# A change to a kernel

A Trainium2 kernel in raw Bass. Each change is traced through the code before it is run; then its result is given, and at the end why.

## The inputs

From the reference program:

~~~python
D_MODEL = 2048
BATCH = 1
SEQ = 512
DEPTH = 2
CHUNK = 64
EPS = 1e-6
NUM_BUCKETS = 32
MAX_DISTANCE = 1024
N_ATTN_HEADS = 16
A_HEADS = N_ATTN_HEADS
A_KV_HEADS = 4
A_HEAD_DIM = D_MODEL // 32
A_WIDTH = A_HEADS * A_HEAD_DIM
A_KV_WIDTH = A_KV_HEADS * A_HEAD_DIM
A_WINDOW = 128
B_HEADS = 4
B_QK_DIM = D_MODEL // 16
B_V_DIM = D_MODEL // 8
B_QK_WIDTH = B_HEADS * B_QK_DIM
B_V_WIDTH = B_HEADS * B_V_DIM
B_CONV = 4
C_HEADS = N_ATTN_HEADS
C_HEAD_DIM = D_MODEL // 16
C_WIDTH = C_HEADS * C_HEAD_DIM
C_LATENT = D_MODEL // 4
C_IDX_HEADS = 8
C_IDX_DIM = D_MODEL // 32
C_TOPK_MAX = 256
C_QUERY_BLOCK = 128
EVEN_WIDTHS = (A_WIDTH, A_KV_WIDTH, A_KV_WIDTH, A_WIDTH,
               B_QK_WIDTH, B_QK_WIDTH, B_V_WIDTH, B_HEADS, B_HEADS, B_V_WIDTH, B_V_WIDTH)
EVEN_IN = sum(EVEN_WIDTHS)
EVEN_OUT = A_WIDTH + B_V_WIDTH
ODD_WIDTHS = (C_WIDTH, C_LATENT, C_IDX_HEADS * C_IDX_DIM, C_IDX_DIM, C_IDX_HEADS, C_WIDTH)
ODD_IN = sum(ODD_WIDTHS)
def setup_inputs(seed: int = 0) -> dict:
    key = jax.random.key(seed)
    ks = jax.random.split(key, 24)
    ne = (DEPTH + 1) // 2
    no = DEPTH // 2
    f32 = jnp.float32
    def nrm(k, shape, scale):
        return jax.random.normal(k, shape, f32) * scale
    def gain(k, shape):
        return 1.0 + 0.02 * jax.random.normal(k, shape, f32)
    return {
        'x': nrm(ks[0], (BATCH, SEQ, D_MODEL), 1.0),
        'rel_bias': nrm(ks[1], (NUM_BUCKETS, N_ATTN_HEADS), 0.3),
        'norm_even': gain(ks[2], (ne, D_MODEL)),
        'w_in_even': nrm(ks[3], (ne, D_MODEL, EVEN_IN), D_MODEL ** -0.5),
        'a_q_norm': gain(ks[4], (ne, A_HEAD_DIM)),
        'a_k_norm': gain(ks[5], (ne, A_HEAD_DIM)),
        'a_sinks': nrm(ks[6], (ne, A_HEADS), 0.5),
        'b_conv_w': nrm(ks[7], (ne, B_CONV, 2 * B_QK_WIDTH), B_CONV ** -0.5),
        'b_conv_b': nrm(ks[8], (ne, 2 * B_QK_WIDTH), 0.02),
        'b_i_bias': nrm(ks[9], (ne, B_HEADS), 0.1),
        'b_f_bias': jnp.linspace(3.0, 6.0, B_HEADS, dtype=f32)[None, :] + nrm(ks[10], (ne, B_HEADS), 0.1),
        'b_out_norm': gain(ks[11], (ne, B_V_WIDTH)),
        'w_out_even': nrm(ks[12], (ne, EVEN_OUT, D_MODEL), EVEN_OUT ** -0.5),
        'norm_odd': gain(ks[13], (no, D_MODEL)),
        'w_in_odd': nrm(ks[14], (no, D_MODEL, ODD_IN), D_MODEL ** -0.5),
        'c_kv_norm': gain(ks[15], (no, C_LATENT)),
        'c_w_uk': nrm(ks[16], (no, C_LATENT, C_HEAD_DIM), C_LATENT ** -0.5),
        'c_w_uv': nrm(ks[17], (no, C_HEADS, C_LATENT, C_HEAD_DIM), C_LATENT ** -0.5),
        'c_q_norm': gain(ks[18], (no, C_HEAD_DIM)),
        'c_k_norm': gain(ks[19], (no, C_HEAD_DIM)),
        'w_out_odd': nrm(ks[20], (no, C_WIDTH, D_MODEL), C_WIDTH ** -0.5),
    }
def setup_inputs(seed=0):
    import zlib
    import numpy as np
    out = dict(_drawn_inputs(seed))
    spreads = {}
    factors = {'norm_even': 4.534,
     'a_q_norm': 8.0,
     'a_k_norm': 8.0,
     'a_sinks': 8.0,
     'b_conv_b': 8.0,
     'b_i_bias': 200.0,
     'b_out_norm': 7.924,
     'norm_odd': 4.739,
     'c_kv_norm': 8.0,
     'c_q_norm': 8.0,
     'c_k_norm': 8.0}
    for name, (base, spread) in spreads.items():
        noise = np.random.default_rng([zlib.crc32(name.encode()), seed]).standard_normal(out[name].shape)
        drawn = base * np.exp(spread * noise) if base else spread * noise
        out[name] = __import__('jax').numpy.asarray(drawn.astype(out[name].dtype))
    for name, factor in factors.items():
        out[name] = (out[name] * factor).astype(out[name].dtype)
    return out
~~~

## The kernel

This version passes the check below. Parts that the changes do not touch are left out, as marked.

~~~python
from contextlib import ExitStack
import numpy as np
import concourse.bass as bass
from concourse import mybir
F32 = mybir.dt.float32
F32R = mybir.dt.float32r
BF16 = mybir.dt.bfloat16
BYTES = {F32: 4, F32R: 4, BF16: 2}
ALU = mybir.AluOpType
ACT = mybir.ActivationFunctionType
AX = mybir.AxisListType.X
P = 128
D = 2048
T = 512
KT = D // P
TT = T // P
# ... lines 17 to 22 stand in the diff
FUTURE = -1e38
A_DIM, A_PAIRS, A_KV = 64, 8, 4
M_HEADS, M_QK, M_V = 4, 128, 256
C_HEADS, C_DIM, C_LAT, C_IH, C_ID, TOPK = 16, 128, 512, 8, 64, 128
# ... lines 27 to 31 left out
E0 = M0 + 8 * M_HEADS
IKW = E0 + KT
IQ0 = IKW + 1
# ... lines 35 to 38 left out
F0 = O0 + 2 * C_HEADS
# ... lines 40 to 57 left out
NREL = 640
NBUCKET = 32
class Panel:
    def __init__(self, base, j=0, per=0):
        self.n = base + per * j
        self.slot = base % 2
        self.fills = base // 2 + (per // 2) * j + 1
        self.primed = not isinstance(self.n, int) or self.n >= 2
class OwnSteps:
    def __init__(self, eng, sem):
        self.eng, self.sem, self.base, self.k = eng, sem, 0, 0
    def mark(self, ins):
        ins.then_inc(self.sem, 1)
        self.k += 1
    def settle(self):
        self.eng.wait_ge(self.sem, self.base + self.k)
    def link(self, ins):
        self.mark(ins)
        self.settle()
# ... lines 77 to 84 left out
        self.even = even
# ... lines 86 to 99 left out
EVEN, ODD = Unit(True), Unit(False)
def trunk_program(nc, panels, xT, cols_in, const_src, onehot_in, rel_in, wuk_src, outT):
# ... lines 102 to 110 left out
    def zone(start):
        at = [start]
        def place(name, shape, dt=F32):
            size = int(np.prod(shape[1:])) * BYTES[dt]
            t = nc.alloc_sbuf_tensor_at(name, shape, dt, offset=at[0])
            at[0] += -(-size // 32) * 32
            assert at[0] <= nc.sbuf_usable_end, (name, at[0])
            return t
        place.at = at
        return place
# ... lines 121 to 130 left out
    kgain = fixed("kgain", [P, 2])
    nsink = fixed("nsink", [P, 8 * A_PAIRS])
    epsc = fixed("epsc", [P, 1])
# ... lines 134 to 138 left out
    esink = fixed("esink", [P, 8])
    rinv = fixed("rinv", [P, 8])
    iwt = fixed("iwt", [P, TT, C_IH])
# ... lines 142 to 161 stand in the diff
    acol = za("acol", [P, 16])
# ... lines 163 to 171 stand in the diff
    sqx = zone(region)("sqx", [P, 4, T])
    zs = zone(s_at)
    kf = [zs(f"kf{i}", [P, T]) for i in range(2)]
    vf = [zs(f"vf{i}", [P, T]) for i in range(2)]
    ksq = [zs(f"ksq{i}", [P, T]) for i in range(2)]
    krt = zs("krt", [P, T])
    kn = zs("kn", [P, T])
    zs = zone(s_at)
    gi, gf, gu, gb, ga, g1 = (zs(f"g_{x}", [4, T]) for x in "ifuba1")
    zm = zone(region)
    cx = zm("cx", [P, 3 + T])
    cy = zm("cy", [P, T])
# ... lines 184 to 190 stand in the diff
    tho = [zm(f"tho{i}", [P, T]) for i in range(2)]
    G = [zm(f"G{i}", [P, T]) for i in range(2)]
    em = zm("em", [P, T])
    E = zm("E", [P, 1280])
# ... lines 195 to 201 left out
    V = zo("V", [P, TT, C_HEADS * C_DIM])
    kk = zo("kk", [P, T])
    q_c = zo("q_c", [P, T])
    zf_c = zo("zf_c", [P, T])
    s_o = zo.at[0]
# ... lines 207 to 209 left out
    os_c = zo("os_c", [P, T])
    bias_c = zo("bias_c", [P, 1280])
    sq_c = PT_c[:, 0:T]
    mask_c = zo("mask_c", [P, 1280], BF16)
    th_c = os_c
    zq = zone(s_o)
    kfc = zq("kfc", [P, T])
    ksqc = zq("ksqc", [P, T])
# ... lines 218 to 230 stand in the diff
    latf = zx("latf", [P, LT, T])
    sc = zx("sc", [P, 1152])
    wuk = zx("wuk", [P, LT, C_DIM])
    assert zx.at[0] <= xs_at + 4 * KT * T
# ... lines 235 to 240 left out
    SC_AT = {1: 0, 2: 256, 3: 640}
    EOFF = [0, 512, 896, 1152]
# ... lines 243 to 248 left out
    with ExitStack() as ctx:
        B = [ctx.enter_context(nc.psum_tensor(f"B{i}", [P, T], F32)) for i in range(8)]
        def sem(name):
# ... lines 252 to 260 stand in the diff
        (sq_ok, qss_mm, rtq_ok, lg_mm, bias_in, negm_ok, sk_ok, p_ok, pt_mm, pt_ok, pv_mm, os_ok, oT_mm, cat_ok,
         th_ok) = map(sem, ("sq_ok qss_mm rtq_ok lg_mm bias_in negm_ok sk_ok p_ok pt_mm pt_ok pv_mm os_ok oT_mm "
                            "cat_ok th_ok").split())
        (m_par, m_conv, m_cth, m_qk, m_bc, m_st, m_T, m_E, m_sel, m_P, m_vT, m_vA, m_gth, m_num, m_h, m_hsq, m_ss,
         m_rtk, m_cat, m_em) = map(sem, ("m_par m_conv m_cth m_qk m_bc m_st m_T m_E m_sel m_P m_vT m_vA m_gth m_num m_h "
                                   "m_hsq m_ss m_rtk m_cat m_em").split())
        res_in = [sem("res_in0"), sem("res_in1")]
        x1_out = sem("x1_out")
        y_out = [sem("y_out0"), sem("y_out1")]
        (iw_mm, iw_ok, isc_mm, rl_ok, rl_used, rl_used3, lsq_ok, lss_mm, lrt_ok, lat_ok, lath_ok, latl_ok, ck_mm,
         cksq_ok, ckss_mm, ckrt_ok, kk_ok, mask_ok, x1_ss, wuk_in) = map(sem, (
# ... lines 272 to 274 left out
        taken8 = [sem(f"taken8_{r}") for r in range(UNROLL)]
        dve_own, act_own, pool_own = sem("dve_own"), sem("act_own"), sem("pool_own")
        def u_of(u, j):
            return j if u.even else A_PAIRS + j
# ... lines 279 to 282 left out
        def _(sp):
            def load(pn):
                if pn.primed:
                    sp.wait_ge(lo_done, pn.n - 1)
                sp.dma_start(raw[pn.slot][:, :, :].rearrange("p k c -> p (k c)"),
# ... lines 288 to 297 stand in the diff
                load(Panel(1, i, 2))
        @block.gpsimd
        def _(pool):
            own = OwnSteps(pool, pool_own)
            pool.memset(epsc[:, :], EPS).then_inc(setup, 1)
# ... lines 303 to 307 left out
            pool.tensor_tensor(ss4[:, :, :], ss4[:, :, :], sq4[:, :, :], ALU.add).then_inc(x_sqp, 1)
            pool.dma_start(once[:, :], onehot_in).then_inc(tab_in, 16)
            pool.dma_start(rel_sb[:, :], rel_in).then_inc(tab_in, 16)
# ... lines 311 to 321 left out
            def mask_bias_a(unit):
                pool.wait_ge(bias_in, 16 * unit)
                pool.tensor_tensor(bias_a[:, :, :], bias_a[:, :, :], wm[:, :].unsqueeze(1).to_broadcast([P, 2, 256]),
                                   ALU.add).then_inc(bias_ok, 1)
# ... lines 326 to 331 left out
            with pool.Fori(1, M_HEADS + 1) as made:
                pool.wait_ge(cat_ok, A_PAIRS)
                pool.wait_ge(m_E, made)
                for s in range(TT):
                    blk = E[:, EOFF[s]:EOFF[s] + P]
                    last = pool.affine_select(out=blk, in_=blk, pattern=[[1, P]], compare_op=ALU.is_ge, fill=0.0,
# ... lines 338 to 345 stand in the diff
            def load_res(src, m, s):
                pool.dma_start(res[s][:, :], src[bass.ds(m, 1), :, :].rearrange("a p n -> p (a n)"))\
                    .then_inc(res_in[s], 16)
# ... lines 349 to 352 left out
            def even_out(i, last=False):
                for s in range(2):
                    m = 2 * i + s
                    pool.wait_ge(evac_done, E0 + m + 1)
# ... lines 357 to 362 left out
                    add = pool.tensor_tensor(ssum[:, :], ssum[:, :], ptmp[:, :], ALU.add)
# ... lines 364 to 382 left out
            dst = sc[:, SC_AT[t]:SC_AT[t] + T]
# ... lines 384 to 421 left out
        def _(pe):
            def mm(out, lhsT, rhs, start=True, stop=True):
                return nc.tensor.matmul(out, lhsT, rhs, start=start, stop=stop)
# ... lines 425 to 430 left out
            def main_panel(pn, conv=None, between=None, tiles=range(KT)):
                if tiles[0] == 0:
                    pe.wait_ge(lo_done, pn.n + 1)
                    if pn.primed:
                        pe.wait_ge(evac_done, pn.n - 1)
                acc, w1, w2 = B[pn.slot], wh[pn.slot], wl[pn.slot]
                for k in tiles:
                    if between and k in between:
                        between[k]()
                    if conv is not None:
                        wait_tile(conv, k)
                    mm(acc[:, :], w1[:, k, :], hh[:, k, :], k == 0, False)
                    mm(acc[:, :], w1[:, k, :], hl[:, k, :], False, False)
                    last = mm(acc[:, :], w2[:, k, :], hh[:, k, :], False, k == KT - 1)
                if tiles[-1] == KT - 1:
                    last.then_inc(mm_done, 1)
            def transpose4(bank, src, rows_=P):
                for t in range(TT):
                    last = nc.tensor.transpose(bank[:, t * P:t * P + rows_], src[:, t * P:(t + 1) * P],
# ... lines 450 to 469 stand in the diff
                pe.wait_ge(p_ok, u_of(u, j) + 1)
                n = len(u.pv)
                for i, (b, s, _) in enumerate(u.pv):
                    last = nc.tensor.transpose(B[2 + i // 4][:, (i % 4) * P:(i % 4 + 1) * P], S[:, s:s + P], ident)
                    if i % 4 == 3 or i == n - 1:
                        last.then_inc(pt_mm, 1)
            def weighted_values(u, j):
                PT, n = PT_a if u.even else PT_c, len(u.pv)
                for i, (b, _, vt) in enumerate(u.pv):
                    if i % 4 == 0:
                        pe.wait_ge(pt_ok, pt_of(u, j) + i // 4 + 1)
                    if u.even:
                        rhs = vA[:, vt, bass.ds((j // 2) * A_DIM, A_DIM)]
                    else:
                        rhs = V[:, vt, bass.ds(j * C_DIM, C_DIM)]
                    last = mm(B[6][:, b * u.ow:(b + 1) * u.ow], PT[:, i * P:(i + 1) * P], rhs,
                              i == 0 or u.pv[i - 1][0] != b, i == n - 1 or u.pv[i + 1][0] != b)
                last.then_inc(pv_mm, 1)
            def rest_of_unit(u, j):
                return {0: lambda: transpose_weights(u, j), 6: lambda: weighted_values(u, j),
                        12: lambda: outputs(u, j)}
# ... lines 491 to 507 stand in the diff
                    main_panel(Panel(3))
                if p == 0:
                    pe.wait_ge(tab_sb, 1)
                pe.wait_ge(ksq_ok, p + 1)
                mm(B[2 + p][:, :], block1, ksq[p][:, :]).then_inc(kss_mm, 1)
# ... lines 513 to 534 left out
            def head(h, first=False):
# ... lines 536 to 568 left out
                def head_squares():
                    pe.wait_ge(m_hsq, h + 1)
                    for v in range(2):
                        last = mm(B[5][:, :], ones, Tm[:, v * T:(v + 1) * T], v == 0, v == 1)
                    last.then_inc(m_ss, 1)
                main_panel(pn[7], between={2: head_squares})
# ... lines 575 to 581 stand in the diff
                main_panel(Panel(E0 + 1, i, 2))
            main_panel(Panel(IKW), conv=2)
            pe.wait_ge(x1_ss, 1)
            mm(B[7][:, :], ones, ssum[:, :]).then_inc(ss_mm, 1)
            main_panel(Panel(IKW + 1))
            main_panel(Panel(IKW + 2))
            pe.wait_ge(evac_done, IKW + 1)
            pe.wait_ge(ss_rt, 2)
            for t in range(TT):
                last = nc.tensor.transpose(B[7][:, C_IH * t:C_IH * (t + 1)], iwf[:, t * P:(t + 1) * P],
                                           ident[0:C_IH, 0:C_IH])
            last.then_inc(iw_mm, 1)
            main_panel(Panel(IKW + 3))
            main_panel(Panel(IKW + 4))
# ... lines 596 to 608 stand in the diff
                                                    11: lambda: index_scores(c + 1, 1)})
            main_panel(Panel(CKV + 3))
            pe.wait_ge(lsq_ok, LT)
# ... lines 612 to 620 left out
            for g in range(4):
# ... lines 622 to 634 left out
                for t in range(TT):
                    if (g, t) == (1, 3):
                        pe.wait_ge(ckrt_ok, 1)
                    dst = B[4 * (g % 2) + t][:, :]
                    tok = slice(t * P, (t + 1) * P)
# ... lines 640 to 644 left out
            main_panel(Panel(O0 + 1))
            pe.wait_ge(evac_done, O0 + 1)
            pe.wait_ge(kk_ok, 1)
# ... lines 648 to 656 stand in the diff
                main_panel(Panel(F0 + 1, i, 2))
        @block.scalar
        def _(act):
            own = OwnSteps(act, act_own)
            A = nc.scalar.activation
            def split_hi(pn):
                act.wait_ge(raw_in[pn.slot], 16 * pn.fills)
                if pn.primed:
                    act.wait_ge(mm_done, pn.n - 1)
                A(wh[pn.slot][:, :, :], raw[pn.slot][:, :, :], ACT.Copy).then_inc(hi_done, 1)
            def act_hi(k, gain=None):
                A(hh[:, k, :], xs[:, k, :], ACT.Copy, scale=col(gain + k) if gain is not None else 1.0)\
                    .then_inc(h_hi, 1)
            def after_q(u, j, first=False, lookahead=True):
                pn = Panel(A0 if u.even else O0, j, 2)
                act.wait_ge(mm_done, pn.n + 1)
                if not first:
                    move_blocks(u, j - 1)
# ... lines 675 to 682 stand in the diff
            def move_blocks(u, j):
                PT = PT_a if u.even else PT_c
                for i in range(u.banks):
                    act.wait_ge(pt_mm, pt_of(u, j) + i + 1)
                    w = min(T, P * len(u.pv) - i * T)
                    A(PT[:, i * T:i * T + w], B[2 + i][:, 0:w], ACT.Copy).then_inc(pt_ok, 1)
            def after_z(u, j, last=False):
                base = (A0 if u.even else O0) + 1
                S, zf, th = (S_a, zf_a, th_a) if u.even else (S_c, zf_c, th_c)
                n = 8 if u.even else 4
                act.wait_ge(qss_mm, u_of(u, j) + 1)
                A(rtq[:, 0:n], B[6][:, 0:n], ACT.Sqrt, bias=epsc[:, :], scale=u.inv_dim).then_inc(rtq_ok, 1)
# ... lines 695 to 703 stand in the diff
                for b, t, h, w, _, _, s in u.blocks:
                    ins = A(S[:, s:s + w], S[:, s:s + w], ACT.Exp, bias=negm[:, b:b + 1],
                            accum_out=sums[:, b:b + 1])
                if u.even:
                    act.wait_ge(sk_ok, j + 1)
                    ins = A(esink[:, :], sink_arg[:, :], ACT.Exp)
# ... lines 710 to 729 stand in the diff
                A(ksq[p][:, :], kf[p][:, :], ACT.Square).then_inc(ksq_ok, 1)
            for p in range(2):
                split_hi(Panel(4 + p))
                act.wait_ge(kss_mm, p + 1)
                if p:
                    act.wait_ge(kd_ok, 1)
                A(krt[:, :], B[2 + p][:, :], ACT.Sqrt, bias=epsc[:, :], scale=1.0 / A_DIM).then_inc(krt_ok, 1)
# ... lines 737 to 742 stand in the diff
            own.link(A(gu[:, :], gu[:, :], ACT.Exp, scale=-1.0))
            A(gu[:, :], gu[:, :], ACT.Ln, bias=ones[0:4, 0:1]).then_inc(gate_u, 1)
            after_q(EVEN, 0, first=True)
            act.wait_ge(acol_mm, 1)
            A(acol[:, :].rearrange("p (h t) -> p t h", t=TT), B[7][:, 0:16].rearrange("p (t h) -> p t h", t=TT),
              ACT.Copy).then_inc(acol_ok, 1)
# ... lines 749 to 752 left out
            def head(h, first=False, last=False):
# ... lines 754 to 767 left out
                for s in range(TT):
                    c = slice(EOFF[s], EOFF[s] + T - s * P)
                    ins = A(E[:, c], Tm[:, c], ACT.Exp, scale=-1.0)
# ... lines 771 to 781 left out
                A(tho[1][:, :], ogf[:, :], ACT.Tanh, scale=0.5).then_inc(m_gth, 1)
                act.wait_ge(m_h, h + 1)
                for v in range(2):
                    ins = A(Tm[:, v * T:(v + 1) * T], hn[v][:, :], ACT.Square)
                ins.then_inc(m_hsq, 1)
                ahead(6)
                act.wait_ge(evac_done, pn[6].n + 1)
                A(m_th[:, :], ogf[:, :], ACT.Tanh, scale=0.5).then_inc(m_gth, 1)
                act.wait_ge(m_ss, h + 1)
                A(em[:, :], B[5][:, :], ACT.Sqrt, bias=epsc[:, :], scale=1.0 / M_V).then_inc(m_rtk, 1)
                if not last:
# ... lines 793 to 803 stand in the diff
                act.wait_ge(evac_done, pn[7].n + 1)
                A(m_th[:, :], ogf[:, :], ACT.Tanh, scale=0.5).then_inc(m_gth, 1)
            head(0, first=True)
# ... lines 807 to 813 left out
            with act.Fori(0, KT // 2 - 1) as i:
                for s in range(2):
                    act.wait_ge(mm_done, E0 + 2 * i + s + 1)
                    split_hi(Panel(E0 + 2 + s, i, 2))
            split_hi(Panel(IKW))
            act.wait_ge(mm_done, IKW)
            for k in range(KT):
                act.wait_ge(evac_done, E0 + k + 1)
                act_hi(k, G_ODD)
            split_hi(Panel(IKW + 1))
            def ahead(n):
                act.wait_ge(mm_done, n + 1)
# ... lines 826 to 838 stand in the diff
                for h in range(C_IH):
                    act.wait_ge(isc_mm, done + 1)
                    if done >= 2 * C_IH + 4:
                        act.wait_ge(rl_used3, h - 3)
                    elif done >= 4:
                        act.wait_ge(rl_used, done - 3)
                    A(rl[done % 4][:, 0:P * (t + 1)], B[2 + done % 4][:, 0:P * (t + 1)], ACT.Relu,
                      scale=float(C_ID) ** -0.5).then_inc(rl_ok, 1)
# ... lines 847 to 865 left out
            for g in range(4):
                if g == 1:
                    act.wait_ge(ckss_mm, 1)
                    A(krc[:, :], B[7][:, :], ACT.Sqrt, bias=epsc[:, :], scale=1.0 / C_DIM).then_inc(ckrt_ok, 1)
                ahead(U0 + g)
                if g == 0:
                    act.wait_ge(rl_used3, C_IH)
                for t in range(TT):
                    ins = A(V[:, t, g * T:(g + 1) * T], B[4 * (g % 2) + t][:, :], ACT.Copy)
                ins.then_inc(evac_done, 1)
            after_z(ODD, 0)
            with act.Fori(1, C_HEADS - 1) as j:
                after_q(ODD, j)
# ... lines 879 to 888 stand in the diff
            with act.Fori(0, KT // 2 - 1) as i:
                for s in range(2):
                    act.wait_ge(mm_done, F0 + 2 * i + s + 1)
                    split_hi(Panel(F0 + 2 + s, i, 2))
        @block.vector
        def _(dve):
            own = OwnSteps(dve, dve_own)
            V_ = nc.vector
            def split_lo(pn):
                dve.wait_ge(hi_done, pn.n + 1)
                V_.tensor_tensor(wl[pn.slot][:, :, :], raw[pn.slot][:, :, :], wh[pn.slot][:, :, :].bitcast(F32),
                                 ALU.subtract).then_inc(lo_done, 1)
            def evac(pn, out, rows_=slice(0, P), out_rows=None):
                dve.wait_ge(mm_done, pn.n + 1)
                return V_.tensor_tensor(out, B[pn.slot][rows_, :], rstd[rows_, :], ALU.mult)
# ... lines 904 to 910 stand in the diff
                else:
                    ins = V_.scalar_tensor_tensor(hl[:, k, :], xs[:, k, :], col(gain + k), hi, ALU.mult, ALU.subtract)
                ins.then_inc(h_lo, 1)
            def after_q(u, j, first=False):
# ... lines 915 to 925 stand in the diff
                n, OS = u.nb, os_a if u.even else os_c
                dve.wait_ge(p_ok, u_of(u, j) + 1)
                tot = sums
# ... lines 929 to 932 left out
                dve.wait_ge(pv_mm, u_of(u, j) + 1)
                V_.tensor_tensor(OS[:, :].rearrange("p (b d) -> p b d", b=n),
                                 B[6][:, :].rearrange("p (b d) -> p b d", b=n),
                                 rinv[:, 0:n].unsqueeze(2).to_broadcast([P, n, u.ow]), ALU.mult).then_inc(os_ok, 1)
# ... lines 937 to 956 stand in the diff
                dve.wait_ge(bias_ok, u_of(u, j) + 1)
                for b, t, h, w, bank, c, s in u.blocks:
                    own.mark(V_.scalar_tensor_tensor(S[:, s:s + w], B[bank][:, c:c + w], rq[:, b:b + 1],
# ... lines 960 to 962 left out
                if u.even:
# ... lines 964 to 969 left out
                    V_.tensor_tensor(sink_arg[:, :], negm[:, :], ns, ALU.subtract).then_inc(sk_ok, 1)
                else:
                    for b, t, h, w, bank, c, s in u.blocks:
                        ins = V_.tensor_reduce(negm[:, b:b + 1], S[:, s:s + w], AX, ALU.max, negate=True)
                    ins.then_inc(negm_ok, 1)
# ... lines 975 to 993 stand in the diff
                V_.tensor_tensor(ss4[:, :, :], ss4[:, :, :], sq[:, :, :], ALU.add).then_inc(x_ss, 1)
                dve.wait_ge(x_ss, c + 1)
            dve.wait_ge(ss_rt, 1)
            own.link(V_.reciprocal(rstd[:, :], krt[:, :]))
            for p in range(2):
                evac(Panel(p), kf[p][:, :]).then_inc(evac_done, 1)
                split_lo(Panel(2 + p))
            for p in range(2):
                evac(Panel(2 + p), vf[p][:, :]).then_inc(evac_done, 1)
# ... lines 1003 to 1012 stand in the diff
            own.mark(evac(Panel(GATES), gi[:, :], slice(0, 4)))
            evac(Panel(GATES), gf[:, :], slice(32, 36)).then_inc(evac_done, 1)
            split_lo(Panel(6))
# ... lines 1016 to 1018 left out
            V_.tensor_scalar(gf[:, :], gf[:, :], cols[0:4, F_BIAS:F_BIAS + 1], None, ALU.add).then_inc(gate_f, 1)
            dve.wait_ge(gate_f, 1)
            dve.wait_ge(gate_u, 1)
            own.link(V_.scalar_tensor_tensor(gf[:, :], gf[:, :], 0.0, gu[:, :], ALU.min, ALU.subtract))
            own.link(V_.tensor_tensor_scan(gb[:, :], g1[:, :], gf[:, :], 0.0, ALU.mult, ALU.add))
            V_.tensor_tensor(ga[:, :], gi[:, :], gb[:, :], ALU.subtract).then_inc(gate_a, 1)
# ... lines 1025 to 1030 stand in the diff
            with dve.Fori(1, A_PAIRS) as j:
                own.enter(j, 1, EVEN_STEPS)
                after_q(EVEN, j)
                after_z(EVEN, j)
            own.leave(A_PAIRS - 1)
            def head(h, first=False, last=False):
# ... lines 1037 to 1041 left out
                V_.tensor_copy(selcur[:, :], const[0:4, bass.ds(IDENT + h, 1)].to_broadcast([4, P])).then_inc(m_par, 1)
# ... lines 1043 to 1045 left out
                for u, dst in ((0, qs), (1, ks)):
# ... lines 1047 to 1053 left out
                    for tap in range(3):
                        ins = V_.scalar_tensor_tensor(cy[:, :], cx[:, tap:tap + T], hp[:, 4 * u + tap:4 * u + tap + 1],
# ... lines 1056 to 1064 left out
                for s in range(TT):
                    ins = V_.tensor_scalar(Tm[:, EOFF[s]:EOFF[s] + T - s * P], B[5][:, s * P:T], acur[:, s:s + 1], 0.0,
# ... lines 1067 to 1072 left out
                for s, (bank, c) in enumerate([(2, 0), (3, 0), (4, 0), (3, 384)]):
                    w = T - s * P
                    e = E[:, EOFF[s]:EOFF[s] + w]
                    ins = V_.scalar_tensor_tensor(e, B[bank][:, c:c + w], 0.25 * float(M_QK) ** -0.5, e,
# ... lines 1077 to 1088 left out
                for w in range(2):
                    ins = V_.tensor_tensor(hn[w][:, :], B[2 + w][:, :], dd[:, :], ALU.mult)
# ... lines 1091 to 1136 left out
            dve.wait_ge(ss_rt, 2)
            V_.reciprocal(rstd[:, :], rt_tmp[:, :]).then_inc(rstd_ok, 1)
            dve.wait_ge(rstd_ok, 1)
            own.mark(evac(Panel(IKW), ik[0:64, :], slice(0, 64)))
# ... lines 1141 to 1149 stand in the diff
                for h in range(C_IH):
                    done = C_IH * (t - 1) + h
                    dve.wait_ge(rl_ok, done + 1)
                    src = rl[done % 4][:, 0:w]
                    if h == 0:
                        V_.tensor_scalar(dst, src, iwt[:, t, h:h + 1], None, ALU.mult).then_inc(rl_used, 1)
# ... lines 1156 to 1158 left out
                    dve.wait_ge(rl_used, done + 1)
            def take(t, rounds):
                w, at = P * (t + 1), SC_AT[t]
                dst = sc[:, at:at + w]
# ... lines 1163 to 1181 left out
            def make_mask(t):
                w, at = P * (t + 1), SC_AT[t]
# ... lines 1184 to 1220 left out
            for t in range(1, TT):
                ins = make_mask(t)
                own.mark(ins) if t < TT - 1 else ins.then_inc(mask_ok, 1)
# ... lines 1224 to 1226 left out
            with dve.Fori(1, C_HEADS - 1) as j:
                own.enter(j, 1, ODD_STEPS)
                after_q(ODD, j)
                after_z(ODD, j)
            own.leave(C_HEADS - 2)
# ... lines 1232 to 1238 stand in the diff
            def odd_out(i, last=False):
                for s in range(2):
                    pn = Panel(F0 + s, i, 2)
# ... lines 1242 to 1245 left out
                    V_.tensor_tensor(yt[s][:, :], B[pn.slot][:, :], res[s][:, :], ALU.add).then_inc(evac_done, 1)
# ... lines 1247 to 1342 left out
~~~

## The check

Each version is built for the chip and then run in the instruction-level simulator with its race detector on. The run must end, and the outputs must be finite and agree with the reference within bounds. A version can fail by a data race, a semaphore race, a deadlock, NaN or inf, wrong values, a read of memory that it has not written, or a refusal by the build. The simulator fills memory that was never written with NaN and refuses most reads of bytes that still belong to an earlier tile.

## Change 1, to the kernel above

~~~diff
--- before.py
+++ after.py
@@ -17,6 +17,7 @@
 EPS = 1e-6
 NEG = -1e30
 POOL_TILES = range(6, 14)
+MIX_ORDER = [0, 6, 1, 7, 2, 8, 3, 9, 4, 10, 5, 11, 12, 13, 14, 15]
 LO_BEFORE = [0, KT, 2 * KT - len(POOL_TILES), 3 * KT - len(POOL_TILES)]
 UNROLL = 4
 TAKEN = -3e38
@@ -142,20 +143,21 @@
     v8 = fixed("v8", [P, 8])
     region = top[0]
     za = zone(region)
-    kd = za("kd", [P, A_KV, T])
-    qm = za("qm", [P, 2, T])
+    kh = za("kh", [P, A_KV, T], F32R)
+    kl = za("kl", [P, A_KV, T], F32R)
+    qst_at = za.at[0]
+    qst = za("qst", [P, 2, T], F32R)
+    qf = za("qf", [P, T])
     sq_a = za("sq_a", [P, T])
     bias_a = za("bias_a", [P, 2, 256])
     zf_a = za("zf_a", [P, T])
     th_a = za("th_a", [P, T])
-    sz_a = za("sz_a", [P, T])
     s_at = za.at[0]
     S_a = za("S_a", [P, 8 * 256])
     pt_at = za.at[0]
     PT_a = za("PT_a", [P, 4 * T])
     os_a = za("os_a", [P, T])
     vA = za("vA", [P, TT, A_KV * A_DIM])
-    za.at[0] += 2048
     keep_at = za.at[0]
     wm = za("wm", [P, 256])
     rows = za("rows", [4, 2, T])
@@ -163,9 +165,10 @@
     hp = za("hp", [P, 12])
     acur = za("acur", [P, TT])
     selcur = za("selcur", [4, P])
-    once = za("once", [32, NREL])
-    tab = za("tab", [16, NREL])
-    rel_sb = za("rel_sb", [NBUCKET, 16])
+    zs = zone(qst_at)
+    once = zs("once", [32, NREL])
+    tab = zs("tab", [16, NREL])
+    rel_sb = zs("rel_sb", [NBUCKET, 16])
     zs = zone(s_at)
     ss4 = zs("ss4", [P, 4, T])
     sq4 = zs("sq4", [P, 4, T])
@@ -184,7 +187,7 @@
     cth = zm("cth", [P, T])
     qs = zm("qs", [P, T])
     ks = zm("ks", [P, T])
-    early_end = region + 4 * (A_KV * T + 3 * T)
+    early_end = region + 4 * (2 * A_KV * T)
     assert zm.at[0] <= early_end
     zm.at[0] = early_end
     mvf = [zm(f"mvf{i}", [P, T]) for i in range(2)]
@@ -218,13 +221,17 @@
     zq = zone(pt_o + 4 * T)
     krc = zq("krc", [P, T])
     zq = zone(region)
-    iq = zq("iq", [P, TT, T])
+    iqst = zq("iqst", [P, C_IH, T], F32R)
+    ikh = zq("ikh", [P, T], F32R)
+    ikl = zq("ikl", [P, T], F32R)
     ik = zq("ik", [P, T])
     iwf = zq("iwf", [C_IH, T])
     rl = [zq(f"rl{i}", [P, T]) for i in range(4)]
+    iqf = rl[0:2]
+    assert zq.at[0] <= region + 4 * TT * C_HEADS * C_DIM
+    zq = zone(s_o)
     latsq = zq("latsq", [P, LT, T])
-    latr = zq("latr", [P, T])
-    assert zq.at[0] <= region + 4 * TT * C_HEADS * C_DIM
+    latr = os_c
     zx = zone(xs_at)
     lath = zx("lath", [P, LT, T], F32R)
     latl = zx("latl", [P, LT, T], F32R)
@@ -252,9 +259,9 @@
             return ctx.enter_context(nc.semaphore(name))
         raw_in = [sem("raw_in0"), sem("raw_in1")]
         (hi_done, lo_done, mm_done, evac_done, h_hi, h_lo, const_in, tab_in, tab_mm, tab_sb, tab_out, toep_out,
-         x_sq, x_ss, ss_mm, ss_rt, setup, rstd_ok, cols_ok, x_sqp, h_lo2, bias_ok) = map(sem, (
+         x_sq, x_ss, ss_mm, ss_rt, setup, rstd_ok, cols_ok, x_sqp, h_lo2, bias_ok, q_hi, q_lo, kn_ok, kh_ok, iq_hi, iq_lo) = map(sem, (
              "hi_done lo_done mm_done evac_done h_hi h_lo const_in tab_in tab_mm tab_sb tab_out toep_out "
-             "x_sq x_ss ss_mm ss_rt setup rstd_ok cols_ok x_sqp h_lo2 bias_ok").split())
+             "x_sq x_ss ss_mm ss_rt setup rstd_ok cols_ok x_sqp h_lo2 bias_ok q_hi q_lo kn_ok kh_ok iq_hi iq_lo").split())
         x_in = [sem(f"x_in{i}") for i in range(4)]
         (ksq_ok, kss_mm, krt_ok, kd_ok, vT_mm, vA_ok, gate_f, gate_u, gate_a, acol_mm, acol_ok) = map(sem, (
             "ksq_ok kss_mm krt_ok kd_ok vT_mm vA_ok gate_f gate_u gate_a acol_mm acol_ok").split())
@@ -288,10 +295,10 @@
                              panels[bass.ds(pn.n, 1), :, :].rearrange("a p n -> p (a n)")).then_inc(raw_in[pn.slot], 16)
             sp.dma_start(cols[:, :], cols_in).then_inc(cols_ok, 16)
             for c in range(4):
+                if c < 2:
+                    load(Panel(c))
                 sp.dma_start(xs[:, 4 * c:4 * c + 4, :],
                              xT[4 * c:4 * c + 4, :, :].rearrange("k p n -> p k n")).then_inc(x_in[c], 16)
-                if c < 2:
-                    load(Panel(c))
             sp.dma_start(const[:, :], const_src).then_inc(const_in, 16)
             with sp.Fori(1, NPANEL // 2) as i:
                 load(Panel(0, i, 2))
@@ -338,8 +345,8 @@
                                               base=0, channel_multiplier=-1)
                 last.then_inc(m_sel, 1)
             def act_lo2(phase):
-                for i, k in enumerate(POOL_TILES):
-                    pool.wait_ge(h_hi, KT * phase + k + 1)
+                for k in POOL_TILES:
+                    pool.wait_ge(h_hi, KT * phase + MIX_ORDER.index(k) + 1)
                     pool.tensor_tensor(hl[:, k, :], xs[:, k, :], hh[:, k, :].bitcast(F32), ALU.subtract)\
                         .then_inc(h_lo2, 1)
             act_lo2(1)
@@ -450,20 +457,24 @@
                                                ident[0:rows_, 0:rows_])
                 return last
             def logits(u, j):
-                q, sq, k = (None, sq_a, kd) if u.even else (q_c, sq_c, kk)
+                sq = sq_a if u.even else sq_c
                 pe.wait_ge(sq_ok, u_of(u, j) + 1)
                 for t in range(TT):
                     w = 2 if u.even else 1
                     last = mm(B[6][:, w * t:w * t + w], sq[:, t * P:(t + 1) * P],
                               head1 if u.even else ones[:, 0:1])
                 last.then_inc(qss_mm, 1)
+                if u.even:
+                    pe.wait_ge(q_lo, j + 1)
                 for b, t, h, w, bank, c, _ in u.blocks:
                     dst = B[bank][:, c:c + w]
+                    tok = slice(t * P, (t + 1) * P)
                     if u.even:
-                        last = mm(dst, qm[:, h, t * P:(t + 1) * P],
-                                  kd[:, :, :].rearrange("p g n -> p (g n)")[:, bass.ds((j // 2) * T + (t + 1) * P - w, w)])
+                        keys = bass.ds((j // 2) * T + (t + 1) * P - w, w)
+                        mm(dst, qst[:, h, tok], kh[:, :, :].rearrange("p g n -> p (g n)")[:, keys], True, False)
+                        last = mm(dst, qst[:, h, tok], kl[:, :, :].rearrange("p g n -> p (g n)")[:, keys], False, True)
                     else:
-                        last = mm(dst, q_c[:, t * P:(t + 1) * P], kk[:, 0:w])
+                        last = mm(dst, q_c[:, tok], kk[:, 0:w])
                 last.then_inc(lg_mm, 1)
             def transpose_weights(u, j):
                 S = S_a if u.even else S_c
@@ -491,17 +502,18 @@
             def outputs(u, j):
                 pe.wait_ge(os_ok, u_of(u, j) + 1)
                 transpose4(B[7], os_a if u.even else os_c).then_inc(oT_mm, 1)
-            def sum_squares():
+            def bias_table():
                 pe.wait_ge(tab_in, 32)
                 mm(B[2][0:16, 0:512], rel_sb[:, :], once[:, 0:512])
                 mm(B[3][0:16, 0:NREL - 512], rel_sb[:, :], once[:, 512:NREL]).then_inc(tab_mm, 1)
+            def sum_squares():
                 pe.wait_ge(const_in, 16)
                 pe.wait_ge(x_ss, 2)
                 for k in range(4):
                     last = mm(B[7][:, :], ones, ss4[:, k, :], k == 0, k == 3)
                 last.then_inc(ss_mm, 1)
             main_panel(Panel(0), conv=0)
-            main_panel(Panel(1), between={8: sum_squares})
+            main_panel(Panel(1), between={6: sum_squares, 12: bias_table})
             main_panel(Panel(2))
             for p in range(2):
                 if p:
@@ -575,7 +587,7 @@
             head(0, first=True)
             with pe.Fori(1, M_HEADS) as h:
                 head(h)
-            main_panel(Panel(E0), conv=1)
+            main_panel(Panel(E0), conv=1, tiles=MIX_ORDER)
             main_panel(Panel(E0 + 1))
             with pe.Fori(1, KT // 2) as i:
                 main_panel(Panel(E0, i, 2))
@@ -596,13 +608,14 @@
             done = 0
             def index_scores(t, half):
                 nonlocal done
-                pe.wait_ge(evac_done, IQ0 + 4)
+                pe.wait_ge(iq_lo, 5)
                 w = P * (t + 1)
                 for h in range(4 * half, 4 * half + 4):
                     if done >= 4:
                         pe.wait_ge(rl_ok, done - 3)
-                    r = slice(64 * (h % 2), 64 * (h % 2) + 64)
-                    mm(B[2 + done % 4][:, 0:w], iq[r, h // 2, t * P:(t + 1) * P], ik[r, 0:w]).then_inc(isc_mm, 1)
+                    dst, tok = B[2 + done % 4][:, 0:w], slice(t * P, (t + 1) * P)
+                    mm(dst, iqst[:, h, tok], ikh[:, 0:w], True, False)
+                    mm(dst, iqst[:, h, tok], ikl[:, 0:w], False, True).then_inc(isc_mm, 1)
                     done += 1
             for c in range(3):
                 main_panel(Panel(CKV + c), between={5: lambda: index_scores(c + 1, 0),
@@ -648,9 +661,10 @@
             logits(ODD, 0)
             with pe.Fori(1, C_HEADS) as j:
                 unit(ODD, O0, j)
-            main_panel(Panel(F0), conv=3, tiles=range(KT - 1))
-            main_panel(Panel(F0 + 1), tiles=range(KT - 1), between=rest_of_unit(ODD, C_HEADS - 1))
-            main_panel(Panel(F0), conv=3, tiles=[KT - 1])
+            main_panel(Panel(F0), conv=3, tiles=MIX_ORDER[:-1])
+            main_panel(Panel(F0 + 1), tiles=range(KT - 1), between={
+                0: lambda: transpose_weights(ODD, C_HEADS - 1), 4: lambda: weighted_values(ODD, C_HEADS - 1),
+                8: lambda: outputs(ODD, C_HEADS - 1), 13: lambda: main_panel(Panel(F0), conv=3, tiles=[KT - 1])})
             main_panel(Panel(F0 + 1), tiles=[KT - 1])
             with pe.Fori(1, KT // 2) as i:
                 main_panel(Panel(F0, i, 2))
@@ -675,8 +689,11 @@
                 split_hi(Panel((A0 if u.even else O0) + 2, j, 2))
                 act.wait_ge(evac_done, pn.n + 1)
                 if u.even:
-                    A(sq_a[0:64, :], qm[0:64, 0, :], ACT.Square)
-                    A(sq_a[64:128, :], qm[64:128, 1, :], ACT.Square).then_inc(sq_ok, 1)
+                    for h in range(2):
+                        r = slice(64 * h, 64 * h + 64)
+                        ins = A(qst[r, h, :], qf[r, :], ACT.Copy)
+                    ins.then_inc(q_hi, 1)
+                    A(sq_a[:, :], qf[:, :], ACT.Square).then_inc(sq_ok, 1)
                 else:
                     act.wait_ge(pv_mm, u_of(u, j))
                     A(sq_c, q_c[:, :], ACT.Square).then_inc(sq_ok, 1)
@@ -695,9 +712,11 @@
                 if not last:
                     split_hi(Panel(base + 2, j, 2))
                 else:
-                    for k in range(8):
+                    for i, k in enumerate(MIX_ORDER[:12]):
                         act.wait_ge(cat_ok, A_PAIRS + k + 1)
                         act_hi(k)
+                        if i == 5:
+                            split_hi(Panel(F0 + 1))
                 act.wait_ge(evac_done, Panel(base, j, 2).n + 1)
                 A(th[:, :], zf[:, :], ACT.Tanh, scale=0.5).then_inc(th_ok, 1)
                 act.wait_ge(negm_ok, u_of(u, j) + 1)
@@ -710,20 +729,22 @@
                 ins.then_inc(p_ok, 1)
             act.wait_ge(cols_ok, 16)
             for c in range(4):
+                if c == 0:
+                    split_hi(Panel(0))
                 act.wait_ge(x_in[c], 16)
                 for k in range(4 * c, 4 * c + 4):
                     act_hi(k, G_EVEN)
-                if c < 2:
-                    split_hi(Panel(c))
+                if c == 2:
+                    split_hi(Panel(1))
             A(sqx[:, :, :], xs[:, 8:12, :], ACT.Square).then_inc(x_sq, 1)
             act.wait_ge(x_sqp, 1)
             A(sq4[:, :, :], xs[:, 12:16, :], ACT.Square).then_inc(x_sq, 1)
+            act.wait_ge(ss_mm, 1)
+            act.wait_ge(setup, 1)
+            A(krt[:, :], B[7][:, :], ACT.Sqrt, bias=epsc[:, :], scale=1.0 / D).then_inc(ss_rt, 1)
             act.wait_ge(tab_mm, 1)
             A(tab[:, 0:512], B[2][0:16, :], ACT.Copy)
             A(tab[:, 512:NREL], B[3][0:16, 0:NREL - 512], ACT.Copy).then_inc(tab_sb, 1)
-            act.wait_ge(ss_mm, 1)
-            act.wait_ge(setup, 1)
-            A(krt[:, :], B[7][:, :], ACT.Sqrt, bias=epsc[:, :], scale=1.0 / D).then_inc(ss_rt, 1)
             for p in range(2):
                 split_hi(Panel(2 + p))
                 act.wait_ge(evac_done, p + 1)
@@ -737,6 +758,11 @@
                 act.wait_ge(vT_mm, p + 1)
                 A(vA[:, :, p * P:(p + 1) * P], B[4 + p][:, :].rearrange("p (t d) -> p t d", t=TT),
                   ACT.Copy).then_inc(vA_ok, 1)
+                act.wait_ge(kn_ok, p + 1)
+                for a in range(2):
+                    for b in range(2):
+                        ins = A(kh[64 * b:64 * b + 64, 2 * p + a, :], kn[64 * a:64 * a + 64, :], ACT.Copy)
+                ins.then_inc(kh_ok, 1)
             split_hi(Panel(6))
             act.wait_ge(gate_f, 1)
             own.link(A(gu[:, :], gf[:, :], ACT.Abs))
@@ -793,11 +819,11 @@
                     ahead(7)
                 else:
                     act.wait_ge(mm_done, E0)
-                    for k in range(KT - 2):
+                    for k in MIX_ORDER[:KT - 2]:
                         if k >= 8:
                             act.wait_ge(m_cat, k - 7)
                         act_hi(k)
-                        if k == 2:
+                        if k == 7:
                             act.wait_ge(evac_done, pn[7].n + 1)
                             A(m_th[:, :], ogf[:, :], ACT.Tanh, scale=0.5).then_inc(m_gth, 1)
                     return
@@ -826,13 +852,24 @@
                 split_hi(Panel(n + 2))
             act.wait_ge(ss_mm, 2)
             A(rt_tmp[:, :], B[7][:, :], ACT.Sqrt, bias=epsc[:, :], scale=1.0 / D).then_inc(ss_rt, 1)
+            def index_hi(n):
+                act.wait_ge(evac_done, n + 1)
+                if n == IKW:
+                    ins = A(ikh[:, :], ik[:, :], ACT.Copy)
+                else:
+                    for h in range(2):
+                        r = slice(64 * h, 64 * h + 64)
+                        ins = A(iqst[r, 2 * (n - IQ0) + h, :], iqf[(n - IQ0) % 2][r, :], ACT.Copy)
+                ins.then_inc(iq_hi, 1)
             for n in range(IKW, IKW + 3):
                 ahead(n)
+                index_hi(n)
             act.wait_ge(iw_mm, 1)
             A(iwt[:, :, :].rearrange("p t h -> p (t h)"), B[7][:, 0:TT * C_IH], ACT.Copy,
               scale=float(C_IH) ** -0.5).then_inc(iw_ok, 1)
             for n in range(IKW + 3, CKV):
                 ahead(n)
+                index_hi(n)
             done = 0
             def relu_scores(t):
                 nonlocal done
@@ -879,10 +916,9 @@
                 after_z(ODD, j)
             after_q(ODD, C_HEADS - 1)
             after_z(ODD, C_HEADS - 1, last=True)
-            for k in range(8, KT - 1):
+            for k in MIX_ORDER[12:KT - 1]:
                 act.wait_ge(cat_ok, A_PAIRS + k + 1)
                 act_hi(k)
-            split_hi(Panel(F0 + 1))
             move_blocks(ODD, C_HEADS - 1)
             act.wait_ge(cat_ok, A_PAIRS + KT)
             act_hi(KT - 1)
@@ -904,7 +940,7 @@
             def act_lo(k, phase, gain=None):
                 if phase in (1, 3) and k in POOL_TILES:
                     return
-                dve.wait_ge(h_hi, KT * phase + k + 1)
+                dve.wait_ge(h_hi, KT * phase + (MIX_ORDER.index(k) if phase in (1, 3) else k) + 1)
                 hi = hh[:, k, :].bitcast(F32)
                 if gain is None:
                     ins = V_.tensor_tensor(hl[:, k, :], xs[:, k, :], hi, ALU.subtract)
@@ -915,11 +951,16 @@
                 base = A0 if u.even else O0
                 pn = Panel(base, j, 2)
                 if u.even:
-                    evac(pn, qm[0:64, 0, :], slice(0, 64))
-                    evac(pn, qm[64:128, 1, :], slice(64, 128)).then_inc(evac_done, 1)
+                    evac(pn, qf[:, :]).then_inc(evac_done, 1)
                 else:
                     evac(pn, q_c[:, :]).then_inc(evac_done, 1)
                 split_lo(Panel(base + 2, j, 2))
+                if u.even:
+                    dve.wait_ge(q_hi, j + 1)
+                    for h in range(2):
+                        r, o = slice(64 * h, 64 * h + 64), slice(64 - 64 * h, 128 - 64 * h)
+                        ins = V_.tensor_tensor(qst[o, h, :], qf[r, :], qst[r, h, :].bitcast(F32), ALU.subtract)
+                    ins.then_inc(q_lo, 1)
                 if not first:
                     normalise(u, j - 1)
             def normalise(u, j):
@@ -937,20 +978,21 @@
             def gate_out(u, j):
                 dve.wait_ge(oT_mm, u_of(u, j) + 1)
                 V_.scalar_tensor_tensor(xs[:, bass.ds(j, 1), :].rearrange("p a n -> p (a n)"), B[7][:, :], 0.5,
-                                        (sz_a if u.even else zf_c)[:, :], ALU.mult, ALU.mult).then_inc(cat_ok, 1)
+                                        (zf_a if u.even else zf_c)[:, :], ALU.mult, ALU.mult).then_inc(cat_ok, 1)
             def after_z(u, j, first=False, last=False):
                 base = (A0 if u.even else O0) + 1
                 S, th = (S_a, th_a) if u.even else (S_c, th_c)
-                zf, sz = (zf_a, sz_a) if u.even else (zf_c, zf_c)
+                zf = zf_a if u.even else zf_c
                 n = u.nb
                 if not first:
                     gate_out(u, j - 1)
-                    if not u.even:
-                        dve.wait_ge(cat_ok, u_of(u, j))
+                    dve.wait_ge(cat_ok, u_of(u, j))
                 evac(Panel(base, j, 2), zf[:, :]).then_inc(evac_done, 1)
                 if last:
                     for k in range(POOL_TILES[0]):
                         act_lo(k, 3)
+                        if k == 2:
+                            split_lo(Panel(F0 + 1))
                 dve.wait_ge(rtq_ok, u_of(u, j) + 1)
                 own.link(V_.reciprocal(rq[:, 0:n], rtq[:, 0:n]))
                 dve.wait_ge(lg_mm, u_of(u, j) + 1)
@@ -975,19 +1017,18 @@
                 if not last:
                     split_lo(Panel(base + 2, j, 2))
                 dve.wait_ge(th_ok, u_of(u, j) + 1)
-                own.link(V_.scalar_tensor_tensor(sz[:, :], th[:, :], 1.0, zf[:, :], ALU.add, ALU.mult))
+                own.link(V_.scalar_tensor_tensor(zf[:, :], th[:, :], 1.0, zf[:, :], ALU.add, ALU.mult))
             dve.wait_ge(cols_ok, 16)
-            own.mark(V_.memset(qm[0:64, 1, :], 0.0))
-            own.mark(V_.memset(qm[64:128, 0, :], 0.0))
             own.mark(V_.scalar_tensor_tensor(kgain[:, 0:1], col(G_AQ), float(A_DIM) ** -0.5, col(G_AK),
                                              ALU.mult, ALU.mult))
             own.mark(V_.scalar_tensor_tensor(kgain[:, 1:2], col(G_CQ), float(C_DIM) ** -0.5, col(G_CK),
                                              ALU.mult, ALU.mult))
             own.link(V_.tensor_scalar(nsink[:, :], col(SINKS, 8 * A_PAIRS), -1.0, None, ALU.mult))
+            split_lo(Panel(0))
             for k in range(KT):
                 act_lo(k, 0, G_EVEN)
-                if k in (3, 11):
-                    split_lo(Panel(k // 8))
+                if k == 11:
+                    split_lo(Panel(1))
             dve.wait_ge(x_sqp, 1)
             for c, sq in enumerate((sqx, sq4)):
                 dve.wait_ge(x_sq, c + 1)
@@ -1003,10 +1044,14 @@
                 split_lo(Panel(4 + p))
                 dve.wait_ge(krt_ok, p + 1)
                 own.link(V_.reciprocal(kn[:, :], krt[:, :]))
-                own.link(V_.scalar_tensor_tensor(kn[:, :], kf[p][:, :], kgain[:, 0:1], kn[:, :], ALU.mult, ALU.mult))
+                V_.scalar_tensor_tensor(kn[:, :], kf[p][:, :], kgain[:, 0:1], kn[:, :], ALU.mult, ALU.mult)\
+                    .then_inc(kn_ok, 1)
+                dve.wait_ge(kh_ok, p + 1)
                 for a in range(2):
+                    r, g = slice(64 * a, 64 * a + 64), 2 * p + a
                     for b in range(2):
-                        last = V_.tensor_copy(kd[64 * b:64 * b + 64, 2 * p + a, :], kn[64 * a:64 * a + 64, :])
+                        last = V_.tensor_tensor(kl[64 * b:64 * b + 64, g, :], kn[r, :], kh[r, g, :].bitcast(F32),
+                                                ALU.subtract)
                         own.mark(last) if (a, b) != (1, 1) else last.then_inc(kd_ok, 1)
                 dve.wait_ge(kd_ok, p + 1)
             dve.wait_ge(vT_mm, 2)
@@ -1025,6 +1070,7 @@
             dve.wait_ge(gate_a, 1)
             own.link(V_.tensor_tensor_scan(rows[:, 0, :], ga[:, :], ga[:, :], 0.0, ALU.max, ALU.max))
             V_.tensor_tensor(rows[:, 1, :], gb[:, :], rows[:, 0, :], ALU.add).then_inc(gate_a, 1)
+            dve.wait_ge(tab_out, 16)
             after_q(EVEN, 0, first=True)
             dve.wait_ge(acol_mm, 1)
             after_z(EVEN, 0, first=True)
@@ -1141,9 +1187,18 @@
             own.mark(evac(Panel(IKW), ik[64:128, :], slice(0, 64)))
             evac(Panel(IKW), iwf[:, :], slice(64, 72)).then_inc(evac_done, 1)
             split_lo(Panel(IKW + 2))
+            dve.wait_ge(iq_hi, 1)
+            V_.tensor_tensor(ikl[:, :], ik[:, :], ikh[:, :].bitcast(F32), ALU.subtract).then_inc(iq_lo, 1)
             for p in range(4):
-                evac(Panel(IQ0 + p), iq[:, p, :]).then_inc(evac_done, 1)
+                if p >= 2:
+                    dve.wait_ge(iq_lo, p)
+                evac(Panel(IQ0 + p), iqf[p % 2][:, :]).then_inc(evac_done, 1)
                 split_lo(Panel(IQ0 + p + 2))
+                dve.wait_ge(iq_hi, p + 2)
+                for i in range(2):
+                    r, o, h = slice(64 * i, 64 * i + 64), slice(64 - 64 * i, 128 - 64 * i), 2 * p + i
+                    ins = V_.tensor_tensor(iqst[o, h, :], iqf[p % 2][r, :], iqst[r, h, :].bitcast(F32), ALU.subtract)
+                ins.then_inc(iq_lo, 1)
             def add_scores(t):
                 w, at = P * (t + 1), SC_AT[t]
                 dst = sc[:, at:at + w]
@@ -1232,7 +1287,6 @@
             after_q(ODD, C_HEADS - 1)
             after_z(ODD, C_HEADS - 1, last=True)
             act_lo(KT - 2, 3)
-            split_lo(Panel(F0 + 1))
             normalise(ODD, C_HEADS - 1)
             gate_out(ODD, C_HEADS - 1)
             act_lo(KT - 1, 3)
~~~

### Trace

1. Hunks in order.
- `MIX_ORDER`: a tile order used by ACT, PE, DVE and Pool in phases 1 and 3.
- Even zone: `kd`, `qm`, `sz_a` and the 2048-byte pad go; `kh`, `kl`, `qst`, `qf` come. `once`, `tab`, `rel_sb` move onto `qst_at`. `early_end` becomes region+16384.
- Index zone: `iqst`, `ikh`, `ikl`, `iqf = rl[0:2]`; `latsq` moves to `s_o`, `latr = os_c`.
- Semaphores `q_hi q_lo kn_ok kh_ok iq_hi iq_lo`.
- SP load order; Pool `act_lo2` count.
- PE: `logits`, split of `sum_squares`/`bias_table`, E0 order, `index_scores`, the F0/F0+1 ending.
- ACT: `after_q`, `after_z` last, startup, `kh`, phase 1 loop, `index_hi`, ending.
- DVE: counts, `after_q`, `gate_out`/`after_z`, startup, `kl`, `tab_out` wait, `ikl`/`iqst`, `split_lo(Panel(F0 + 1))` moved.

2. Is `MIX_ORDER` a permutation, and do counts follow it? 0,6,1,7,2,8,3,9,4,10,5,11,12..15 is one. ACT produces in that order, and consumers wait `KT * phase + MIX_ORDER.index(k) + 1`. Pool's tiles 6..13 have indices 1,3,5,7,9,11,12,13; DVE's 0..5 have 0,2,4,6,8,10, then 14,15. Both rise. PE starts with k=0 (start flag) and ends at 15 (stop and `mm_done`). `wait_tile` is left out; separate `h_lo`/`h_lo2` counts keep their own orders.

3. Phase 1, ACT: k=8 waits `m_cat` 1, k=13 waits 6, all from heads 0 to 2. The `m_th` tanh now comes after four tiles (0,6,1,7) instead of three. Could DVE need tile 2 before evacuating `pn[7]`? It would wait `h_hi` 21 with ACT held at 20. The DVE lines of the last head are left out, so this is not decidable; the printed lines show no such cycle.

4. Index zone bytes: 16384 + 2·2048 + 2048 + 2048 + 8192 = 32768; the assert bound is 4·4·16·128 = 32768. It holds by equality.

5. Even zone: `kh`+`kl` 16384, `qst` 4096, five 2048 buffers 10240, so `s_at` = 30720; S_a to 38912, PT_a to 47104, os_a to 49152, vA to 53248. The old `keep_at` was 47104, so it gains 6144, while mLSTM buffers move by 2048. With 5184 moved away, `za` grows 960 bytes in all.

6. New aliases for the last attention unit: the early buffers sit on `kh`/`kl`, dead after the last logits. `mvf` is on `qst`, `tho` on `qf`/`sq_a`, G on `bias_a`/`zf_a`, em on `th_a`, E on `S_a`. `gate_out(EVEN, 7)` reads `zf_a`, now under `G[1]`. The writer of G and its waits are left out. E on the Pool side waits `cat_ok, A_PAIRS`.

7. `once`/`tab`/`rel_sb` take 5184 bytes, over `qst` and 1088 bytes of `qf`. Who overwrites first? DVE's `evac(pn, qf)`, after `dve.wait_ge(tab_out, 16)`; ACT's `qst` write waits that `evac_done`. `tab_out` follows `tab_sb`, after `tab_mm`, so all readers are finished. `sqx` under `kh` is read by DVE before its `kn_ok`, which ACT waits.

8. Startup: ACT splits panel 0, then converts; DVE splits 0, then `act_lo`. ACT splits panel 1 after tile 11, as does DVE. PE does `sum_squares` at 6 and `bias_table` at 12, matching ACT's `ss_mm` then `tab_mm`. No cycle. B[2]/B[3] are read by ACT before `tab_sb`, which PE waits before `kss_mm`.

9. `kh`/`kl`, p=0: DVE finishes `kn`, increments `kn_ok` to 1, waits `kh_ok` 1. ACT gets there after `vT_mm` 1. Could that transpose depend on DVE beyond this point? `split_lo(Panel(5))` needs ACT's p=1 split, which already came after the `vT_mm` 1 wait, so it did not; other hidden waits there are not shown. ACT's p=1 waits `kd_ok` 1, issued after `kh_ok` 1. `kn` is rewritten at p=1 after `kh_ok` 1 and `kd_ok` 1. Rows: `kh[64b.., g]` duplicates `kn[64a..]`, and `kh[r, g]` is the copy with b=a, so `kl` is the remainder, with both inputs in one quadrant.

10. `qst`: head h holds hi on rows r, lo on the opposite half o. Contracting 128 rows with duplicated `kh` gives (hi+lo)·kh, then `kl` is added: start True/False, False/True, one block complete before the next clears bits. The zeroed halves of `qm` are no longer needed because both halves are written.

11. Ordering of `qst`/`qf`, j=0, 1, 7: ACT's hi waits `evac_done`; DVE's lo waits `q_hi` j+1; PE waits `q_lo` j+1. Rewrites at j+1 follow `mm_done` of its q panel, a PE instruction after logits(j), and the Trainium skill's TensorE page says matmuls complete in program order. `sq_ok` and `q_lo` carry the ACT and DVE reads into it. Does DVE's `q_hi` wait before `normalise(j-1)` lock? ACT needs `pt_mm` first, from PE's tile-0 hook, which needs only `p_ok`; `os_ok` is wanted at tile 12. It runs on.

12. `zf_a` in place: ACT's tanh reads precede `th_ok`; `gate_out(j-1)` reads, then `wait_ge(cat_ok, j)` precedes the new evac. Loop `own` steps per trip are unchanged, since no link or mark was added or removed there.

13. Index: `iq_hi` goes 1 (ik), 2..5; `iq_lo` likewise. p=2 waits `iq_lo` 2, which p=0 gave, and DVE had waited `iq_hi` 2 before it, so ACT's read of `iqf[0]` is over. ACT `ahead(n)` splits n+2 before `index_hi(n)`, as DVE's `split_lo` needs. PE waits `iq_lo` 5 before scores, hence before ReLU overwrites `rl`. Hi/lo rows match step 10.

14. `latsq` at `s_o` shares bytes with `kfc` and `ksqc`, and possibly `krc`, later used after the latent sum on PE. The middle lines are left out; `krc` waits `ckss_mm`, later in PE order.

15. Ending: ACT's first 12 tiles need `cat_ok` at most 20, while 23 is reached by `gate_out(14)`. At i=5 `split_hi(Panel(F0 + 1))` waits `mm_done` F0, the last z panel. DVE's `act_lo(2, 3)` waits `h_hi` 53, available at i=4, then `split_lo` follows. `hi_done` order F0, F0+1 holds. PE: F0 without 15, F0+1 with hooks at 0, 4, 8, and at 13 F0's tile 15, which increments `mm_done` before F0+1's tile 15. Tile 15 waits ACT after `cat_ok` 24, from outputs at 8. No cycle; accumulators are B[0] and B[1], separate banks.

16. Weighing: every printed chain closes. The riskiest new access is `qf`/`qst` over `tab`, closed by `dve.wait_ge(tab_out, 16)`. What remains is hidden: `G[1]` over `zf_a`, and the tanh position in the last head. The forecast is a pass.

Verdict before the run: it passes the check (chance of passing: 77 in 100).

### Result

The version passed the check.

## Why change 1 passed

A near version failed with a data race:

~~~text
RaceCondition: Single-core race (core 0)
WRITE(qf_76) without proper synchronization with prior op READ(tab_92) that updates tab_out to 16, but this WRITE only waited on tab_out >= 0. The prior op is SDMA packets on SWDGE queue 0 (qPoolDynamic) engines 0,1,2,3,4,5,6,7,8,9,10,11,12,13,14,15 (#2 on engine 0).
Prior Instruction I-215 :  PL DMACopy wait:S[tab_sb]>=1 out=[dt.float32@tab_d_set:[[640, 16], [1, 640]]] in=[dt.float32@tab_92_set:[[640, 16], [1, 640]]] queue=qPoolDynamic mode=Copy oob_is_err=True cce_op=AluOpType.bypass single_packet=False ant_dge_precooked=False  update:S[tab_out]+=16
[cut]
~~~

From that version to this one:

~~~diff
--- before.py
+++ after.py
@@ -1071,4 +1071,5 @@
             own.link(V_.tensor_tensor_scan(rows[:, 0, :], ga[:, :], ga[:, :], 0.0, ALU.max, ALU.max))
             V_.tensor_tensor(rows[:, 1, :], gb[:, :], rows[:, 0, :], ALU.add).then_inc(gate_a, 1)
+            dve.wait_ge(tab_out, 16)
             after_q(EVEN, 0, first=True)
             dve.wait_ge(acol_mm, 1)
~~~

The easiest place to break is the new overlay. `zs = zone(qst_at)` puts `once`, `tab` and `rel_sb` (2560, 2560 and 64 bytes per partition) over `qst` (4096) and the start of `qf`. `tab` occupies bytes 2560 to 5119, so it covers the last 1536 bytes of `qst` and the first 1024 of `qf`.

A Pool-issued DMA reads `tab` out to `tab_d` while the other engines go on. The first later writer is DVE's `evac(pn, qf[:, :])` in `after_q(EVEN, 0, first=True)`. The added `dve.wait_ge(tab_out, 16)` stands directly before it. ACT's `qst` copy waits for `evac_done` of that same evacuation, so it is covered too.

The near version lacks only that wait. Its message names WRITE(qf_76) against READ(tab_92), with `tab_out` waited on only to 0.

The deciding rule is the message's: a write must be ordered after the DMA read it overlaps. The Trainium skill's DMA page adds that only the full increment of 16 means the transfer is complete. In the earlier kernel `tab` was placed after `selcur`, off the bytes of `qm`, so no such wait was needed before the first evacuation in `after_q(EVEN, 0, first=True)`.

The trace in hindsight. The forecast was right. Step 7 decided it: it found the overlap of 5184 bytes, 1088 of them on `qf`, named the first writer and quoted the closing wait. The near version's message confirms that pair. Steps 3, 6, 9, 11 and 14 rest partly on left-out lines: the last head, the writer of `G`, the rest of the `vT_mm` chain, the order inside the PE `unit`, and the latent section. The `tab_out` wait on `tab_sb` in step 7 was also unprinted, and the message shows it. The pass settles the open doubts of steps 3, 6, 9 and 14 for the simulator only; a chip was not run.

To carry over. When a setup buffer is moved onto bytes that a later phase writes, find the last asynchronous reader, including an outgoing DMA, and check that the first new writer waits for that DMA's full completion count.
